# A change to a kernel

A Trainium2 kernel in Tile. Each change is traced through the code before it is run; then its result is given, and at the end why.

## The inputs

From the reference program:

~~~python
D_MODEL = 1024
BATCH = 1
SEQ = 512
DEPTH = 2
GRID_W = 64
CTX_LEN = 256
EPS = 1e-6
NA_HEADS = 8
NA_HEAD_DIM = 64
NA_WIDTH = NA_HEADS * NA_HEAD_DIM
NA_WIN_R = 8
NA_WIN_C = 16
NA_QBLOCK_C = 16
NA_KBAND_C = NA_QBLOCK_C + NA_WIN_C
POOL_WINDOWS = (2, 4, 8, 16)
POOL_GROUP = 128
POOL_WIDTH = POOL_GROUP * len(POOL_WINDOWS)
MLA_HEADS = 8
MLA_NOPE = 64
MLA_ROPE = 32
MLA_V = 64
MLA_Q_RANK = 512
MLA_KV_RANK = 256
MLA_QBLOCK = 128
ROPE_BASE = 10000.0
N_BRANCH = 3
BRANCH_W = 512
D_FF = 2816
CONV_W = 3
IN_SIZES = (NA_WIDTH, NA_WIDTH, NA_WIDTH, POOL_WIDTH, MLA_Q_RANK, MLA_KV_RANK, MLA_ROPE, N_BRANCH * D_MODEL)
IN_COLS = 3 * NA_WIDTH + POOL_WIDTH + MLA_Q_RANK + MLA_KV_RANK + MLA_ROPE + N_BRANCH * D_MODEL
kernel_name = 'hybrid_dit_na_pool_mla_block'
_drawn_inputs = setup_inputs
def setup_inputs(seed: int = 0) -> dict:
    key = jax.random.key(seed)
    ks = jax.random.split(key, 24)
    f32 = jnp.float32
    def nrm(k, shape, s):
        return jax.random.normal(k, shape, f32) * s
    def gain(k, n):
        return 1.0 + 0.05 * jax.random.normal(k, (DEPTH, n), f32)
    return {
        'x': nrm(ks[0], (BATCH, SEQ, D_MODEL), 1.0),
        'c': nrm(ks[1], (BATCH, D_MODEL), 1.0),
        'ctx': nrm(ks[2], (BATCH, CTX_LEN, D_MODEL), 1.0),
        'c_ctx': nrm(ks[3], (D_MODEL,), 1.0),
        'w_ada': nrm(ks[4], (DEPTH, D_MODEL, 6 * D_MODEL), 0.5 * D_MODEL ** -0.5),
        'b_ada': nrm(ks[5], (DEPTH, 6 * D_MODEL), 0.02),
        'norm_pre1': gain(ks[6], D_MODEL),
        'norm_post1': gain(ks[7], D_MODEL),
        'norm_pre2': gain(ks[8], D_MODEL),
        'norm_post2': gain(ks[9], D_MODEL),
        'w_in': nrm(ks[10], (DEPTH, D_MODEL, IN_COLS), D_MODEL ** -0.5),
        'na_rpb': nrm(ks[11], (DEPTH, NA_HEADS, 2 * NA_WIN_R - 1, 2 * NA_WIN_C - 1), 0.1),
        'pool_w': nrm(ks[12], (DEPTH, len(POOL_WINDOWS), POOL_GROUP, POOL_GROUP), POOL_GROUP ** -0.5),
        'pool_scale': 1.0 + 0.1 * jax.random.normal(ks[13], (DEPTH, POOL_WIDTH), f32),
        'mla_q_norm': gain(ks[14], MLA_Q_RANK),
        'w_uq': nrm(ks[15], (DEPTH, MLA_Q_RANK, MLA_HEADS * (MLA_NOPE + MLA_ROPE)), MLA_Q_RANK ** -0.5),
        'mla_kv_norm': gain(ks[16], MLA_KV_RANK),
        'w_ukv': nrm(ks[17], (DEPTH, MLA_KV_RANK, MLA_HEADS * (MLA_NOPE + MLA_V)), MLA_KV_RANK ** -0.5),
        'w_branch': nrm(ks[18], (DEPTH, N_BRANCH, BRANCH_W, D_MODEL), BRANCH_W ** -0.5),
        'w_o': nrm(ks[19], (DEPTH, D_MODEL, D_MODEL), D_MODEL ** -0.5),
        'w_up': nrm(ks[20], (DEPTH, D_MODEL, 2 * D_FF), D_MODEL ** -0.5),
        'conv_w': nrm(ks[21], (DEPTH, CONV_W, 2 * D_FF), CONV_W ** -0.5),
        'conv_b': nrm(ks[22], (DEPTH, 2 * D_FF), 0.02),
        'w_down': nrm(ks[23], (DEPTH, D_FF, D_MODEL), D_FF ** -0.5),
    }
def setup_inputs(seed=0):
    import zlib
    import numpy as np
    out = dict(_drawn_inputs(seed))
    spreads = {}
    factors = {'norm_post1': 2.743,
     'norm_post2': 2.789,
     'na_rpb': 8.0,
     'mla_q_norm': 8.0,
     'mla_kv_norm': 8.0,
     'conv_b': 5.55}
    for name, (base, spread) in spreads.items():
        noise = np.random.default_rng([zlib.crc32(name.encode()), seed]).standard_normal(out[name].shape)
        drawn = base * np.exp(spread * noise) if base else spread * noise
        out[name] = jnp.asarray(drawn.astype(out[name].dtype))
    for name, factor in factors.items():
        out[name] = (out[name] * factor).astype(out[name].dtype)
    return out
~~~

## The kernel

This version passes the check below. Parts that the changes do not touch are left out, as marked.

~~~python
import math
from contextlib import ExitStack
import concourse.bass as bass
import concourse.tile as tile
from concourse import mybir
from concourse.masks import make_identity
F32 = mybir.dt.float32
F32R = mybir.dt.float32r
AF = mybir.ActivationFunctionType
ALU = mybir.AluOpType
AX = mybir.AxisListType
PSUM = bass.MemoryType.PSUM
DRAM = bass.MemoryType.DRAM
D = 1024
KD = 8
SX = 512
SC = 256
NL = 2
EPS = 1e-6
FF = 2816
NFT = FF // 128
NEG = -1.0e30
HP = 100
BC = 704
PACE0, PACE1 = 12000.0, 6000.0
POOL_NORM = ()
# ... lines 27 to 33 stand in the diff
NWIN = 47
BIAS_OF_BLOCK = (0, 1, 1, 2)
BAND0 = (0, 8, 24, 32)
class Need:
    def __init__(self, reads=(), takes=(), at=0.0):
        self.reads, self.takes, self.at = reads, takes, at
class Sched:
    HOP = 230.0
    SLACK = 1500.0
    def __init__(self):
        self.t = 0.0
        self.ready, self.last, self.slots, self.slot_of = {}, {}, {}, {}
        self.busy = {}
        self.npool, self.by = 0, {}
        self.back, self.end = None, 0.0
    def pool(self, pool, bufs):
        return _Pool(self, pool, bufs)
    def took(self, key, bufs, name):
        sl = self.slots.setdefault(key, [])
        war = 0.0
        if len(sl) >= bufs:
            old = min(sl, key=lambda x: self.last.get(x, 0.0))
            sl.remove(old)
            war = self.last.get(old, 0.0)
        sl.append(name)
        self.ready[name] = self.last[name] = war
    def free_at(self, key, bufs):
        sl = self.slots.get(key, [])
        return 0.0 if len(sl) < bufs else min(self.last.get(x, 0.0) for x in sl) + self.HOP
    def put(self, eng, start, dur):
        q = self.busy.setdefault(eng, [])
        while len(q) > 40:
            q.pop(0)
        lo = q[0][0] if q else 0.0
        start = max(start, lo)
        for n, (a, b) in enumerate(q):
            if start + dur <= a:
                q.insert(n, (start, start + dur))
                return start + dur
            start = max(start, b)
        q.append((start, start + dur))
        return start + dur
    def op(self, eng, dur, outs, ins, late=0.0):
        t = 0.0
        for x in ins + outs:
            if x in self.ready:
                t = max(t, self.ready[x] + (120.0 if self.by.get(x) == eng else 200.0))
        e = self.end = self.put(eng, t, dur)
        for x in ins + outs:
            if x in self.ready:
                self.last[x] = max(self.last[x], e)
        for x in outs:
            if x in self.ready:
                self.ready[x], self.by[x] = e + late, eng
    def pe(self, dur, out, ins):
        for x in ins:
            if x in self.ready:
                self.t = max(self.t, self.ready[x] + self.HOP)
        if out in self.ready:
            self.t = max(self.t, self.ready[out])
        self.t += dur
        for x in ins + [out]:
            if x in self.ready:
                self.last[x] = max(self.last[x], self.t)
        if out in self.ready:
            self.ready[out], self.by[out] = self.t, "T"
    def when(self, w):
        t = w.at
        for x in w.reads:
            t = max(t, self.ready.get(x.name, 0.0) + self.HOP + self.SLACK)
        for p, tag, bufs in w.takes:
            t = max(t, p.free_at(tag, bufs))
        return t
    def step(self, u):
        w = next(u[3])
        u[2] = w if callable(w) or isinstance(w, Need) else self.t + w
    def run(self, gens):
        live = [[p, n, 0.0, g] for n, (p, g) in enumerate(gens)]
        while live:
            best = None
            for u in live + ([self.back] if self.back else []):
                w = u[2]
                if callable(w):
                    if not w():
                        continue
# ... lines 119 to 142 left out
class _Pool:
    def __init__(self, sch, pool, bufs):
        self.sch, self.pool, self.bufs = sch, pool, bufs
        sch.npool += 1
        self.id = sch.npool
    def tile(self, shape, dt, tag=None, bufs=None, name=None):
        kw = {} if bufs is None else {"bufs": bufs}
        t = self.pool.tile(shape, dt, tag=tag or name, name=name, **kw)
        self.sch.took((self.id, tag or name), bufs or self.bufs, t.name)
        return t
    def free_at(self, tag, bufs):
        return self.sch.free_at((self.id, tag), bufs or self.bufs)
class _Eng:
# ... lines 156 to 158 left out
    def __getattr__(self, op):
        f = getattr(self.eng, op)
        def call(*a, **kw):
            r = f(*a, **kw)
            outs, ins, n, psum, ptr = [], [], 0, False, 0
            for k, v in list(enumerate(a)) + list(kw.items()):
                if hasattr(v, "shape") and hasattr(v, "name"):
                    (outs if k in ("out", "accum_out", 0) else ins).append(v.name)
                    m = 1
                    for d in v.shape[1:]:
# ... lines 169 to 172 left out
            if self.key == "D":
                self.sch.op("D", 4.0 * n * kw["out"].shape[0] / DRATE, outs, ins, 2000.0)
# ... lines 175 to 185 left out
class _NC:
    def __init__(self, sch, nc):
        self.vector = _Eng(sch, "V", nc.vector)
        self.scalar = _Eng(sch, "A", nc.scalar)
        self.gpsimd = _Eng(sch, "P", nc.gpsimd)
        self.sync = _Eng(sch, "D", nc.sync)
        self.tensor = nc.tensor
def body(tc, I, out):
    sch = Sched()
    nc = _NC(sch, tc.nc)
    es = ExitStack()
    def mm(out, lhsT, rhs, start, stop):
        n = 1
        for d in rhs.shape[1:]:
            n *= d
        sch.pe(max(n, 256) * 0.4167 + 2.5 if rhs.dtype == F32R else max(n, 16) * 1.667, out.name, [lhsT.name, rhs.name])
        nc.tensor.matmul(out=out, lhsT=lhsT, rhs=rhs, start=start, stop=stop)
    def tr(out, in_):
        sch.pe(109, out.name, [in_.name])
        nc.tensor.transpose(out=out, in_=in_, identity=ident)
    const = es.enter_context(tc.tile_pool(name="const", bufs=1))
    dram = es.enter_context(tc.tile_pool(name="dram", bufs=1, space=DRAM))
    wp = sch.pool(es.enter_context(tc.tile_pool(name="wp", bufs=1)), 1)
    sm = es.enter_context(tc.tile_pool(name="sm", bufs=8))
    ad = es.enter_context(tc.tile_pool(name="ad", bufs=1))
    psum = {}
    pes = [ExitStack()]
    def psum_pools(name, nmm, n1):
        pes[0].close()
        pes[0] = ExitStack()
        psum["mm"] = sch.pool(pes[0].enter_context(tc.tile_pool(name="mm" + name, bufs=nmm, space=PSUM, reuse_waits="tile")), nmm)
        if n1:
            psum["p1"] = sch.pool(pes[0].enter_context(tc.tile_pool(name="p1" + name, bufs=n1, space=PSUM, reuse_waits="tile")), n1)
    class _P:
        def __init__(self, k):
            self.k = k
        def tile(self, *a, **kw):
            return psum[self.k].tile(*a, **kw)
        def free_at(self, tag, bufs):
            return psum[self.k].free_at(tag, bufs)
    pmm, ps1 = _P("mm"), _P("p1")
    MM, P1 = (pmm, "mm", None), (ps1, "p1", None)
    psum_pools("h", 3, 2)
    man = ExitStack()
    man.enter_context(tc.manual_schedule(engines={mybir.EngineType.PE}))
    ident = const.tile([128, 128], F32, name="ident")
    make_identity(tc.nc, ident)
    ones = const.tile([128, 128], F32, name="ones")
    nc.vector.memset(ones, 1.0)
    sel = const.tile([128, 4], F32, name="sel")
    nc.vector.memset(sel, 0.0)
    nc.vector.memset(sel[:, 0:1], 1.0)
    nc.vector.memset(sel[:, 3:4], 1.0)
    mhalf = const.tile([128, 8], F32, name="mhalf")
    nc.vector.memset(mhalf, -0.5)
    rope_c = const.tile([128, 768], F32, name="rope_c")
    xs = [dram.tile([SX, D], F32, name=f"xs{i}") for i in range(3)]
    cs = [dram.tile([SC, D], F32, name=f"cs{i}") for i in range(2)]
    moda = [dram.tile([2, 6 * D], F32, name=f"moda{i}") for i in range(NL)]
    accd = [dram.tile([8, 128, 768], F32, name=f"accd{i}") for i in range(NL)]
    gated = [dram.tile([8, 128, 768], F32, name=f"gated{i}") for i in range(NL)]
    cnt = {"lo": 0}
    def split(src, n, hi, lo, eng=None, scale=None):
        if scale is not None:
            nc.scalar.activation(out=hi, in_=src, func=AF.Copy, scale=scale)
            nc.vector.scalar_tensor_tensor(out=lo, in0=src, scalar=scale, in1=hi.bitcast(F32),
                                           op0=ALU.mult, op1=ALU.subtract)
            return
        nc.scalar.copy(out=hi, in_=src)
        cnt["lo"] += 1
        e = eng or (nc.gpsimd if cnt["lo"] % 3 == 0 else nc.vector)
        e.tensor_sub(out=lo, in0=src, in1=hi.bitcast(F32))
    class W:
        def __init__(self, src, shape, scale=None):
            self.src, self.shape, self.scale = src, shape, scale
            self.raw = self.w = None
            self.n = 1
            for s_ in shape:
                self.n *= s_
        def dma(self):
# ... lines 266 to 277 stand in the diff
                else:
                    r = lambda t: t[:, :n].rearrange("p (a k c) -> p a k c", a=self.shape[0], k=self.shape[1])
                self.w, self.whi, self.wlo = (r(hi), r(lo)), hi, lo
            return self.w
    def dense(tasks):
        ws = []
        for w, _ in tasks:
            if w is not None and w not in ws:
                ws.append(w)
        pos = {id(w): n for n, w in enumerate(ws)}
        def ahead(n):
            for m in range(n, min(n + 2, len(ws))):
                ws[m].dma()
            if n < len(ws):
                ws[n].prep()
        ahead(0)
        seen = set()
        for w, g in tasks:
            if w is not None:
                w.prep()
                if id(w) not in seen:
                    seen.add(id(w))
                    ahead(pos[id(w)] + 1)
                yield Need([w.whi, w.wlo], [MM])
            yield from g(w.w if w is not None else None)
    def parts(T):
        return [(0, SX), (SX, T)] if T > SX else [(0, T)]
    def mm3(ps, w, mov, nk, T):
        (wh, wl), (mh, ml) = w, mov
        n = 0
        for k in range(nk):
            for ww, mv in ((wh, ml), (wh, mh), (wl, mh)):
                for a, b in parts(T):
                    mm(out=ps[:, a:b], lhsT=ww[:, k, :], rhs=mv[:, k, a:b], start=n == 0, stop=n == 3 * nk - 1)
                n += 1
            if k < nk - 1:
                yield 0
    def evac(ps, hi, lo, scale=None):
        if scale is None:
            nc.scalar.copy(out=hi, in_=ps)
            nc.vector.tensor_sub(out=lo, in0=ps, in1=hi.bitcast(F32))
        else:
            nc.scalar.activation(out=hi, in_=ps, func=AF.Copy if isinstance(scale, float) else AF.Identity, scale=scale)
            nc.vector.scalar_tensor_tensor(out=lo, in0=ps, scalar=scale, in1=hi.bitcast(F32),
                                           op0=ALU.mult, op1=ALU.subtract)
    def rstd_of(ss, ss2=None):
        r = sm.tile([128, 1], F32, tag="rstd", name="rstd")
        nc.gpsimd.tensor_scalar(out=r, in0=ss, scalar1=1.0 if ss2 is None else ss2, scalar2=D * EPS,
                                op0=ALU.mult if ss2 is None else ALU.add, op1=ALU.add)
        nc.gpsimd.tensor_tensor(out=r, in0=r, in1=mhalf[:, 0:1], op=ALU.pow)
        return r
    st = const.tile([128, 8, 2], F32, name="st")
    tch = sm.tile([128, 16], F32, tag="tch", bufs=2, name="tch")
    cin = sm.tile([128, 16], F32, tag="cin", bufs=1, name="cin")
    nc.sync.dma_start(out=cin, in_=I["c2"])
    nc.scalar.activation(out=tch, in_=cin, func=AF.Tanh, scale=0.5)
    nc.vector.scalar_tensor_tensor(out=tch, in0=tch, scalar=1.0, in1=cin, op0=ALU.add, op1=ALU.mult)
    nc.vector.tensor_scalar_mul(out=st.rearrange("p k s -> p (k s)"), in0=tch, scalar1=0.5)
    def ada_end(l, ch, ps, ns):
        sec, half = ch // 2, ch % 2
        gain = {1: "norm_pre1", 2: "norm_post1", 4: "norm_pre2", 5: "norm_post2"}.get(sec)
        cols = slice(ch * 512, (ch + 1) * 512)
        bt = ad.tile([2, 512], F32, tag="adab", bufs=1, name="adab")
        nc.sync.dma_start(out=bt, in_=I["b_ada2"][l, :, cols])
        rt = ad.tile([2, 512], F32, tag="adar", bufs=1, name="adar")
        nc.vector.tensor_add(out=rt, in0=ps[0:2, :], in1=bt)
        if gain is not None:
            gt = ad.tile([2, 512], F32, tag="adag", bufs=1, name="adag")
            nc.sync.dma_start(out=gt, in_=I[gain][l, :, half * 512:(half + 1) * 512])
            nc.gpsimd.tensor_scalar(out=gt, in0=gt, scalar1=32.0, scalar2=None, op0=ALU.mult)
            add = 1.0 if sec in (1, 4) else 0.0
            nc.vector.scalar_tensor_tensor(out=rt, in0=rt, scalar=add, in1=gt, op0=ALU.add, op1=ALU.mult)
        nc.sync.dma_start(out=moda[l][0:ns, cols], in_=rt[0:ns])
    def ada_raw(l, ch, q):
        raw = wp.tile([128, 1024], F32, tag="raw", bufs=3, name="rawa")
        nc.sync.dma_start(out=raw, in_=I["w_ada"][l, ch, q])
        return raw
    def ada_back(items, pace):
        for l, ch, ns in items:
            accs = [ad.tile([128, 512], F32, tag="adacc", bufs=2, name="adacc") for _ in range(ns)]
            for q in range(4):
                raw = ada_raw(l, ch, q)
                yield Need([raw])
                for k in (2 * q, 2 * q + 1):
                    w = raw[:, (k % 2) * 512:(k % 2 + 1) * 512]
                    for s in range(ns):
                        sc = st[:, k, s:s + 1]
# ... lines 365 to 372 left out
            for s in range(ns):
                mm(out=ps[0:2, :], lhsT=sel[:, 2 * s:2 * s + 2], rhs=accs[s], start=s == 0, stop=s == ns - 1)
# ... lines 375 to 391 left out
            ps = ps1.tile([128, 512], F32, tag="p1", name="hps")
            for k in range(4):
                tr(ps[:, k * 128:(k + 1) * 128], t[:, (4 * g + k) * 128:(4 * g + k + 1) * 128])
            pv = ps.rearrange("p (k c) -> p k c", k=4)
            evac(pv, hhi[:, 4 * g:4 * g + 4, tt * 128:(tt + 1) * 128], hlo[:, 4 * g:4 * g + 4, tt * 128:(tt + 1) * 128])
    def softmax_tail(P, n, s):
        r = sm.tile([128, 1], F32, tag="rs", name="rs")
        nc.vector.reciprocal(out=r, in_=s)
        nc.vector.tensor_scalar_mul(out=P[:, :n], in0=P[:, :n], scalar1=r)
    def transpose_n(P, n):
        ps = ps1.tile([128, 512], F32, tag="p1", name="tps")
        for i in range(n):
            tr(ps[:, i * 128:(i + 1) * 128], P[:, i * 128:(i + 1) * 128])
        return ps
    def first2(w0, w1, mov, T, dst):
        ws = (w0.prep(), w1.prep())
        for _ in ws:
            dst.append(pmm.tile([128, 1024], F32, tag="mm", name="f2ps"))
        bounds = [(a, a + 256) for a in range(0, T, 256)]
        n = [0, 0]
        for a, b in bounds:
            tts = range(a // 128, b // 128)
            yield lambda: all(t in tokens for t in tts)
            yield Need(at=max(tokens[t] for t in tts) + sch.HOP)
            for q in range(2):
                (wh, wl), (mh, ml) = ws[q], mov
                c = 0
                for k in range(8):
                    for ww, mv in ((wh, ml), (wh, mh), (wl, mh)):
                        mm(out=dst[q][:, a:b], lhsT=ww[:, k, :], rhs=mv[:, k, a:b], start=c == 0, stop=c == 23)
                        c += 1
                yield 0
    tokens = {}
    def token_chain(g, tt):
        yield from g
        tokens[tt] = sch.end
    SIDES = ("left", "right")
    hes = ExitStack()
    hp = hes.enter_context(tc.tile_pool(name="hp0", bufs=1, side="left", reuse_waits="tile"))
    hhi = hp.tile([128, KD, 768], F32R, tag="hhi", name="hhi")
    hlo = hp.tile([128, KD, 768], F32R, tag="hlo", name="hlo")
    f2 = []
    with tc.tile_pool(name="pre0", bufs=1, side="right", reuse_waits="tile") as pre:
        pre = sch.pool(pre, 1)
        sel34 = pre.tile([34, 2], F32, name="sel34")
        nc.vector.memset(sel34, 0.0)
        nc.vector.tensor_copy(out=sel34[0:2], in_=ident[0:2, 0:2])
        nc.vector.tensor_copy(out=sel34[32:34], in_=ident[32:34, 32:34])
        st34 = pre.tile([128, 8, 34], F32R, name="st34")
        nc.gpsimd.memset(st34.bitcast(F32), 0.0)
        nc.vector.tensor_copy(out=st34[:, :, 0:2], in_=st)
        nc.vector.tensor_sub(out=st34[:, :, 32:34], in0=st, in1=st34[:, :, 0:2].bitcast(F32))
        adac = pre.tile([128, 3, 8], F32, name="adac")
        nc.sync.dma_start(out=adac, in_=I["ada_c"])
        nc.vector.tensor_scalar(out=adac[:, 0], in0=adac[:, 0], scalar1=32.0, scalar2=None, op0=ALU.mult)
        nc.vector.tensor_scalar(out=adac[:, 1], in0=adac[:, 1], scalar1=1.0, scalar2=None, op0=ALU.add)
        NRAW = 5
        xnt = pre.tile([128, KD, 768], F32, tag="xnt", name="xnt")
        raws, xin = {}, {}
        def raw_load(n):
            if n < 16:
                raws[n] = pre.tile([128, 1024], F32, tag="raw0", bufs=NRAW, name="raw0")
                nc.sync.dma_start(out=raws[n], in_=I["w_ada0"][n // 2, n % 2])
        def x_load(i):
            xin[i] = pre.tile([128, D], F32, tag="xt", bufs=6, name="xt")
            src, r = (I["x"], i) if i < 4 else (I["ctx"], i - 4)
            nc.sync.dma_start(out=xin[i], in_=src[r * 128:(r + 1) * 128, :])
        w0 = [W(I["w_in"][0, W_U + 3 - n], (8, 128)) for n in range(2)]
        for f, n in START:
            (raw_load, x_load, lambda n: w0[n].dma())[f](n)
        ahl, evs, col = {}, {}, {}
        def x_prep(i):
            xt = xin[i]
            ss = sm.tile([128, 1], F32, tag="ss", name="ss")
            sq = pre.tile([128, D], F32, tag="sq", name="sq")
            nc.scalar.activation(out=sq, in_=xt, func=AF.Square, accum_out=ss)
            r = rstd_of(ss)
            nc.vector.tensor_scalar_mul(out=xt, in0=xt, scalar1=r)
        def x_turn(i):
# ... lines 471 to 481 stand in the diff
                ahl[n] = hi, lo
        def ada_mm(n):
            if n >= 16:
                return
            b, q = n // 2, n % 2
            if q == 0:
                evs[b] = [ps1.tile([128, 512], F32, tag="p1", name="adaps")]
# ... lines 489 to 508 stand in the diff
            for s in range(2):
                c = slice(0, SX) if s == 0 else slice(SX, 768)
                A, B = ab[:, s:s + 1], ab[:, 2 + s:3 + s]
                nc.scalar.activation(out=hhi[:, b, c], in_=xnt[:, b, c], func=AF.Identity, scale=A, bias=B)
                nc.vector.tensor_scalar(out=xnt[:, b, c], in0=xnt[:, b, c], scalar1=A, scalar2=B, op0=ALU.mult, op1=ALU.add)
                nc.vector.tensor_sub(out=hlo[:, b, c], in0=xnt[:, b, c], in1=hhi[:, b, c].bitcast(F32))
        def u_mm(b):
            if b == 0:
                f2.extend(pmm.tile([128, 1024], F32, tag="mm", name="f2ps") for _ in range(2))
            for c in (slice(0, SX), slice(SX, 768)):
                for q in range(2):
                    wh, wl = w0[q].prep()
                    for n, (ww, mv) in enumerate(((wh, hhi), (wl, hhi), (wh, hlo))):
                        mm(out=f2[q][:, c], lhsT=ww[:, b, :], rhs=mv[:, b, c], start=b + n == 0, stop=b + n == 9)
        ada_split(0)
# ... lines 524 to 556 stand in the diff
        last = l == NL - 1
        TA = 768
        TQ = SX if last else 768
        NTT = TQ // 128
        h = (hhi, hlo)
        sA, sB = SIDES if l == 0 else SIDES[::-1]
        def pool_(st_, name, side, bufs=1):
            return sch.pool(st_.enter_context(tc.tile_pool(name=f"{name}{l}", bufs=bufs, side=side, reuse_waits="tile")), bufs)
        def win(i, scale=None):
            return W(I["w_in"][l, i], (8, 128), scale)
        if l == 0:
            nc.sync.dma_start(out=rope_c, in_=I["rope_c"])
        gn = sm.tile([128, 10], F32, tag="gn", bufs=2, name="gn")
        nc.sync.dma_start(out=gn, in_=I["gains"][l])
        qn, kvn, pscale = gn[:, 0:4], gn[:, 4:6], gn[:, 6:10]
        nc.vector.tensor_scalar_mul(out=qn, in0=qn, scalar1=ATT_SCALE)
        def gate(w, tgt):
            ps = pmm.tile([128, 1024], F32, tag="mm", name="gps")
            yield from mm3(ps, w, h, 8, TQ)
            nc.scalar.activation(out=tgt, in_=ps[:, :TQ], func=AF.Tanh, scale=0.5)
        def branch(w, o, tg):
            ps = pmm.tile([128, 1024], F32, tag="mm", name="mps")
            yield from mm3(ps, w, o, 4, TQ)
            return nc.vector.scalar_tensor_tensor(out=tg, in0=tg, scalar=1.0, in1=ps[:, :TQ], op0=ALU.add, op1=ALU.mult)
        OFF = ((16, 0, SX), (16 + SX + 16, SX, SC))
        NP = 16 + SX + 16 + (SC + 16 if not last else 0)
        strs = OFF[:1] if last else OFF
        pbe = ExitStack()
        pb = pool_(pbe, "pb", sB)
        ophi = pb.tile([128, 4, TQ], F32R, tag="ophi", name="ophi")
        oplo = pb.tile([128, 4, TQ], F32R, tag="oplo", name="oplo")
        pool_d = {}
        def pool_u(g, ps=None):
            def run(w):
                p = ps
                if p is None:
                    p = pmm.tile([128, 1024], F32, tag="mm", name="ups")
                    yield from mm3(p, w, h, 8, TQ)
                eng = nc.vector if g > 1 else nc.gpsimd
                u = pb.tile([128, 816], F32, tag="u", bufs=2, name="u")
                eng.memset(u[:, :NP], 0.0)
                for o, t0, n in strs:
                    nc.scalar.copy(out=u[:, o:o + n], in_=p[:, t0:t0 + n])
                s = u
                for step in range(g + 1):
                    s2 = pb.tile([128, 816], F32, tag="s", bufs=2, name="s")
                    eng.memset(s2[:, 0:8], 0.0)
                    eng.memset(s2[:, NP - 8:NP], 0.0)
                    if step == 0:
                        eng.tensor_add(out=s2[:, 8:NP - 8], in0=s[:, 7:NP - 9], in1=s[:, 8:NP - 8])
                    else:
                        q = 1 << (step - 1)
                        eng.tensor_add(out=s2[:, 8:NP - 8], in0=s[:, 8 - q:NP - 8 - q], in1=s[:, 8 + q:NP - 8 + q])
                    s = s2
                ic = pb.tile([128, 768], F32, tag="ic", bufs=2, name="ic")
                nc.sync.dma_start(out=ic, in_=I["icnt"][g:g + 1, :].to_broadcast([128, 768]))
                dd = pb.tile([128, 768], F32, tag="dd", bufs=2, name="dd")
                for o, t0, n in strs:
                    nc.vector.tensor_mul(out=dd[:, t0:t0 + n], in0=s[:, o:o + n], in1=ic[:, t0:t0 + n])
                    nc.vector.tensor_sub(out=dd[:, t0:t0 + n], in0=dd[:, t0:t0 + n], in1=u[:, o:o + n])
                dh = pb.tile([128, 1, TQ], F32R, tag="dh", bufs=4, name="dh")
                dl = pb.tile([128, 1, TQ], F32R, tag="dl", bufs=4, name="dl")
                split(dd[:, :TQ], TQ, dh[:, 0], dl[:, 0], nc.vector)
                pwr = pb.tile([128, 128], F32, tag="pwr", bufs=4, name="pwr")
                nc.sync.dma_start(out=pwr, in_=I["pool_w"][l, g])
                pwh = pb.tile([128, 1, 128], F32R, tag="pwh", bufs=4, name="pwh")
                pwl = pb.tile([128, 1, 128], F32R, tag="pwl", bufs=4, name="pwl")
                split(pwr, 128, pwh[:, 0], pwl[:, 0], nc.vector)
                pool_d[g] = (pwh, pwl), (dh, dl)
            return run
        def pool_mix(g):
            def run(_):
                ps = pmm.tile([128, 1024], F32, tag="mm", name="pwps")
                yield from mm3(ps, *pool_d[g], 1, TQ)
                evac(ps[:, :TQ], ophi[:, g], oplo[:, g], pscale[:, g:g + 1])
            return run
        def blk(t):
            return t.rearrange("p (b r c) -> p b r c", b=8, r=8)
        def rowm(t):
            return t.rearrange("p (r b c) -> p b r c", b=8, r=8)
        def evac_na(ps, hi, lo, T):
            evac(rowm(ps[:, :SX]), blk(hi[:, :SX]), blk(lo[:, :SX]))
            if T > SX:
                evac(ps[:, SX:T], hi[:, SX:T], lo[:, SX:T])
        qkvt = {}
        def na_proj(p, which):
            def run(w):
                T = TQ if which == "q" else TA
                ps = pmm.tile([128, 1024], F32, tag="mm", name=which + "ps")
                yield from mm3(ps, w, h, 8, T)
                if which != "v":
                    hi = na.tile([128, 768], F32R, tag="qkv", bufs=10, name=which + "h")
                    lo = na.tile([128, 768], F32R, tag="qkv", bufs=10, name=which + "l")
                    evac_na(ps, hi, lo, T)
                    qkvt[p, which] = (hi, lo)
                    return
                v = na.tile([128, 768], F32, tag="qkv", bufs=10, name="v")
                nc.scalar.copy(out=blk(v[:, :SX]), in_=rowm(ps[:, :SX]))
                nc.scalar.copy(out=v[:, SX:], in_=ps[:, SX:TA])
                qkvt[p, "v"] = v
            return run
        def na_vt(p):
            def run(_):
# ... lines 660 to 663 left out
                for i0 in range(0, 10, 4):
# ... lines 665 to 668 left out
                    nc.scalar.copy(out=vt[:, i0:i0 + n, :], in_=tp[:, :n * 128].rearrange("p (k c) -> p k c", k=n))
# ... lines 670 to 674 left out
        def na_unit(p, e, j):
# ... lines 676 to 678 left out
            rows = slice(64 * e, 64 * e + 64)
# ... lines 680 to 687 left out
            for c0 in (0, 256):
                k0 = 8 * BAND0[j] if c0 == 0 else SX
                for n, (a, b) in enumerate(((0, 1), (0, 0), (1, 0))):
                    mm(out=S[:, c0:c0 + 256], lhsT=(qh, ql)[a][rows, 128 * j:128 * j + 128],
                       rhs=(kh, kl)[b][rows, k0:k0 + 256], start=n == 0, stop=n == 2)
# ... lines 693 to 708 left out
            nc.scalar.copy(out=PT, in_=tp)
            yield Need([PT])
            for i in range(4):
                iv = 2 * j + i if i < 2 else 6 + i
                mm(out=ops[rows, j * 128:(j + 1) * 128], lhsT=vt[:, iv, rows], rhs=PT[:, i * 128:(i + 1) * 128],
# ... lines 714 to 718 left out
        def na_ctx_unit(p, e):
# ... lines 720 to 722 left out
            rows = slice(64 * e, 64 * e + 64)
            S = ps1.tile([128, 512], F32, tag="p1", name="Sc")
            for qt in range(2):
                for n, (a, b) in enumerate(((0, 1), (0, 0), (1, 0))):
                    mm(out=S[:, qt * 256:(qt + 1) * 256], lhsT=(qh, ql)[a][rows, SX + qt * 128:SX + (qt + 1) * 128],
                       rhs=(kh, kl)[b][rows, SX:768], start=n == 0, stop=n == 2)
# ... lines 729 to 742 left out
            nc.scalar.copy(out=PT, in_=tp)
            yield Need([PT], [P1])
            opc = ps1.tile([128, 512], F32, tag="p1", name="opc")
            for qt in range(2):
                for i in range(2):
                    mm(out=opc[rows, qt * 128:(qt + 1) * 128], lhsT=vt[:, 8 + i, rows],
                       rhs=PT[:, (2 * qt + i) * 128:(2 * qt + i + 1) * 128], start=i == 0, stop=i == 1)
            evac(opc[rows, 0:256], nahi[rows, p, SX:768], nalo[rows, p, SX:768])
# ... lines 751 to 814 left out
        for p in range(4):
            us = [(e, j) for e in range(2) for j in range(4)] + ([] if last else [("c", 0), ("c", 1)])
            for e, j in us:
                units.append((p, (lambda p=p, j=j: na_ctx_unit(p, j)) if e == "c" else (lambda p=p, e=e, j=j: na_unit(p, e, j))))
        def stream():
            while units:
                p = units[0][0]
                if p not in ready:
                    yield lambda p=p: p in ready
                    continue
# ... lines 825 to 844 left out
        def kr_task(w):
            ps = pmm.tile([128, 1024], F32, tag="mm", name="krps")
# ... lines 847 to 853 left out
        def c_task(key, i, T):
            def run(w):
                ps = pmm.tile([128, 1024], F32, tag="mm", name="cps")
# ... lines 857 to 868 left out
        def c_norm1(key, nt, T):
            def run(_):
# ... lines 871 to 873 left out
                for i in range(nb):
                    mm(out=ps[:, i:i + 1], lhsT=tot[:, i * 128:(i + 1) * 128], rhs=ones[:, 0:1], start=True, stop=True)
# ... lines 876 to 880 left out
                for i in range(nb):
                    rb = cr.tile([128, 128], F32, tag="rb", bufs=6, name="rb")
                    nc.gpsimd.tensor_scalar(out=rb, in0=ones, scalar1=rc[:, i:i + 1], scalar2=None, op0=ALU.mult)
                    cst[key, "rb"].append(rb)
                yield 0
            return run
        def c_norm2(key, nt, T, gg, dh, dl):
            def run(_):
                nb = T // 128
                yield Need(cst[key, "rb"], [MM])
                rs = pmm.tile([128, 1024], F32, tag="mm", name="rsps")
                for i in range(nb):
                    mm(out=rs[:, i * 128:(i + 1) * 128], lhsT=cst[key, "rb"][i], rhs=ident, start=True, stop=True)
# ... lines 894 to 927 left out
        for e, ro in ((0, 64), (1, 32)):
            kk = krt[ro:ro + 32]
            nc.scalar.copy(out=Kt[e][0][ro:ro + 32], in_=kk)
            nc.vector.tensor_sub(out=Kt[e][1][ro:ro + 32], in0=kk, in1=Kt[e][0][ro:ro + 32].bitcast(F32))
        ml = pool_(mes, "ml", sB, 2)
        V = ml.tile([128, 6, 8, 128], F32R, tag="V", bufs=1, name="V")
        def v_task(w):
            wvh, wvl = w
            for tt in range(6):
                ps = ps1.tile([128, 512], F32, tag="p1", name="vps")
                n = 0
                for k in range(2):
                    for a, b in ((ckh, wvl), (ckh, wvh), (ckl, wvh)):
                        mm(out=ps, lhsT=a[:, k, tt * 128:(tt + 1) * 128], rhs=b[:, k, :], start=n == 0, stop=n == 5)
# ... lines 942 to 947 left out
        def piece(wk, mov, nk, a, b, res):
            yield Need((), [P1])
            ps = ps1.tile([128, 512], F32, tag="p1", name="pps")
            res.append(ps[:, :b - a])
            n = 0
            for k in range(nk):
                for ww, mv in ((0, 1), (0, 0), (1, 0)):
                    mm(out=res[-1], lhsT=wk[ww][:, k, :], rhs=mov[mv][:, k, a:b], start=n == 0, stop=n == 3 * nk - 1)
# ... lines 956 to 959 left out
        def rope_task(g):
            def run(w):
                rh = ml.tile([128, TQ], F32R, tag="rh", bufs=1, name="rh")
                rl = ml.tile([128, TQ], F32R, tag="rl", bufs=1, name="rl")
                for a, b in parts(TQ):
                    ts = []
                    for q, tab in enumerate((rope_c, rope_s)):
# ... lines 967 to 970 left out
                        ts.append(t[:, :b - a])
                    nc.gpsimd.tensor_add(out=ts[0], in0=ts[0], in1=ts[1])
                    nc.scalar.copy(out=rh[:, a:b], in_=ts[0])
# ... lines 974 to 976 left out
        def pair_task(p):
            def run(w):
                for key, mov, nk, k0, T in (("k", (ckh, ckl), 2, 4, TA), ("q", (cqh, cql), 4, 0, TQ)):
                    hi = ml.tile([128, T], F32R, tag=key + "h", bufs=1, name=key + "h")
                    lo = ml.tile([128, T], F32R, tag=key + "l", bufs=1, name=key + "l")
                    for a, b in parts(T):
                        r = []
                        yield from piece((w[0][:, k0:], w[1][:, k0:]), mov, nk, a, b, r)
                        evac(r[0], hi[:, a:b], lo[:, a:b])
                    staged[key] = (hi, lo)
# ... lines 987 to 1006 left out
        def scores(hd, qp, q2):
            e = hd % 2
            kr0, kr1 = KR[e]
            S = pmm.tile([128, 1024], F32, tag="mm", name="S")
            mx = sm.tile([128, 6], F32, tag="mx", name="mxm")
            P = ml.tile([128, 768], F32, tag="P", bufs=NP_, name="P")
            if q2 is not None:
                qs = slice(qp * 256 + q2 * 128, qp * 256 + (q2 + 1) * 128)
                for n, (a, b) in enumerate(((0, 1), (0, 0), (1, 0))):
                    for c0, c1 in ((0, SX), (SX, 768)):
                        mm(out=S[:, c0:c1], lhsT=Qt[e][a][kr0:kr1, qs], rhs=Kt[e][b][kr0:kr1, c0:c1], start=n == 0, stop=n == 2)
# ... lines 1018 to 1020 left out
            else:
                for z in range(2):
                    for n, (a, b) in enumerate(((0, 1), (0, 0), (1, 0))):
                        mm(out=S[:, z * 256:(z + 1) * 256], lhsT=Qt[e][a][kr0:kr1, SX + z * 128:SX + (z + 1) * 128],
# ... lines 1025 to 1044 left out
        def apply(hd, qp):
# ... lines 1046 to 1071 left out
            for i in range(nkt):
                for t in (pth, ptl):
                    mm(out=po[:, 0:256], lhsT=V[:, k0 + i, hd, :], rhs=t[:, i, :], start=n == 0, stop=n == 2 * nkt - 1)
                    n += 1
            o1 = ml.tile([128, 256], F32, tag="o1", bufs=1, name="o1")
            nc.scalar.copy(out=o1[0:64], in_=po[64:128, 0:256])
# ... lines 1078 to 1104 left out
        mhi = mt.tile([128, KD, 768], F32R, tag="mhi", name="mhi")
        mlo = mt.tile([128, KD, 768], F32R, tag="mlo", name="mlo")
# ... lines 1107 to 1109 left out
        for p in range(4):
            nc.scalar.copy(out=omhi[:, p], in_=om[:, p])
# ... lines 1112 to 1127 left out
        with tc.tile_pool(name=f"mg{l}", bufs=2, side=sB, reuse_waits="tile") as mg_:
            mg_ = sch.pool(mg_, 2)
            def mla_merge(d):
                def m(w):
# ... lines 1132 to 1139 left out
                    late.append((d, ac))
# ... lines 1141 to 1155 left out
        with tc.tile_pool(name=f"wo{l}", bufs=1, side=sA, reuse_waits="tile") as wo:
# ... lines 1157 to 1171 left out
            def wo_task():
                G = [load_mod(l, 2, s, wo, f"m2{s}") for s in range(NTT // 4 + (NTT % 4 > 0))]
                for hf in range(2):
# ... lines 1175 to 1179 left out
                    for tt in range(NTT):
                        ps = pmm.tile([128, 1024], F32, tag="mm", name="yps")
                        n = 0
                        for k in range(8):
                            for a, b in ((mhi, ws[k][1]), (mhi, ws[k][0]), (mlo, ws[k][0])):
                                mm(out=ps[:, 0:512], lhsT=a[:, k, tt * 128:(tt + 1) * 128], rhs=b,
# ... lines 1186 to 1211 left out
        def up_task(n):
            def run(w):
                if n < 2:
                    ps = f2[n]
                else:
                    ps = pmm.tile([128, 1024], F32, tag="mm", name="ffps")
# ... lines 1218 to 1237 left out
                for hf in range(2):
# ... lines 1239 to 1243 left out
                    wd.append((wh, wl))
                gts[it] = (gh, gl, wd)
            return run
        def down(tt, its, first):
            ps = pmm.tile([128, 1024], F32, tag="mm", name="dps")
            for hf in range(2):
                n = 0
                for it in its:
                    gh, gl, wd = gts[it]
                    for a, b in ((gh, wd[hf][1]), (gh, wd[hf][0]), (gl, wd[hf][0])):
                        mm(out=ps[:, hf * 512:(hf + 1) * 512], lhsT=a[:, tt * 128:(tt + 1) * 128], rhs=b,
# ... lines 1255 to 1257 left out
            if first:
                nc.scalar.copy(out=y[:, tt], in_=ps)
# ... lines 1260 to 1269 left out
        for gi, gs in enumerate(groups):
            its = list(range(it, it + gs))
            tasks += up[2 * it:2 * it + 2]
            if pend is not None:
                tasks.append((None, down_task(pend, pend[0] == 0)))
# ... lines 1275 to 1283 left out
        with tc.tile_pool(name=f"po{l}", bufs=1, side=sA, reuse_waits="tile") as po_:
# ... lines 1285 to 1288 left out
            def end_down():
                parts3 = {}
                def half(tt, hf, its):
                    if (tt, hf) not in parts3:
                        parts3[tt, hf] = pmm.tile([128, 1024], F32, tag="mm", name="dps")
                    ps = parts3[tt, hf]
                    for it in its:
                        gh, gl, wd = gts[it]
                        for n, (a, b) in enumerate(((gh, wd[hf][1]), (gh, wd[hf][0]), (gl, wd[hf][0]))):
                            mm(out=ps[:, 0:512], lhsT=a[:, tt * 128:(tt + 1) * 128], rhs=b,
# ... lines 1299 to 1347 left out
def _arrays(i):
# ... lines 1349 to 1370 left out
    rows = np.broadcast_to(r8, (8, 8))
    qr = np.concatenate([rows.ravel()] * 2)[:, None]
    kr_ = np.concatenate([rows.ravel()] * 4)[None, :]
# ... lines 1374 to 1377 left out
    for j in (0, 1, 3):
# ... lines 1379 to 1384 left out
        rp.append(padded[:, :, rr, rc].reshape(2, 8, 128, 256))
# ... lines 1386 to 1404 left out
    ab = lambda t: np.stack([t[..., :FF].reshape(t.shape[:-1] + (NFT, 128)), t[..., FF:].reshape(t.shape[:-1] + (NFT, 128))], -2)
    wu = ab(f["w_up"]).reshape(2, 8, 128, 44, 128)
    a["w_up"] = c(wu.transpose(0, 3, 2, 1, 4).reshape(2, 44, 128, 1024))
    cw = np.concatenate([f["conv_w"], f["conv_b"][:, None, :]], 1)
    a["conv"] = c(ab(cw).reshape(2, 4, 44, 128).transpose(0, 3, 2, 1))
# ... lines 1410 to 1421 left out
    for win in (2, 4, 8, 16):
        r = []
        for L in (SX, SC):
            tt = np.arange(L)
            r.append(1.0 / (np.clip(tt + win // 2, 0, L) - np.clip(tt - win // 2, 0, L)))
        ic.append(np.concatenate(r))
    a["icnt"] = c(np.stack(ic).astype(np.float32))
    return a
def kernel(**inputs):
# ... lines 1431 to 1435 left out
    for name, a in _arrays(inputs).items():
        arrays[f"in_{name}"] = a
        I[name] = nc.dram_tensor(f"in_{name}", a.shape, mybir.dt.from_np(a.dtype), kind="ExternalInput").ap()
# ... lines 1439 to 1443 left out
~~~

## The check

Each version is built for the chip and then run in the instruction-level simulator with its race detector on. The run must end, and the outputs must be finite and agree with the reference within bounds. A version can fail by a data race, a semaphore race, a deadlock, NaN or inf, wrong values, a read of memory that it has not written, or a refusal by the build. The simulator fills memory that was never written with NaN and refuses most reads of bytes that still belong to an earlier tile. Tile gives a tile its slot at its first write; tiles of one tag take their slots in the order in which the code first writes them, while other ready work may be reordered; a deadlock over slots is found when the kernel is built.

## Change 1, to the kernel above

~~~diff
--- before.py
+++ after.py
@@ -27,7 +27,8 @@
 KGAP = 800.0
 T_PRI, S_PRI, K_PRI = 2, 0, 1
 DRATE = 360.0
-APOOL = (1, 5, 9, 13)
+APOOL = (7, 9, 11, 13)
+NF, XDVE = 4, (1, 3, 5)
 START = [(0, 0), (1, 0), (0, 1), (1, 1), (1, 2), (1, 3), (1, 4), (1, 5), (0, 2), (2, 0), (0, 3), (2, 1), (0, 4)]
 ATT_SCALE = 96 ** -0.5
 W_Q, W_K, W_V, W_U, W_CQ, W_CKV, W_KR, W_G = 0, 4, 8, 12, 16, 20, 22, 23
@@ -266,12 +267,12 @@
             if self.raw is None:
                 self.raw = wp.tile([128, 1024], F32, tag="raw", bufs=3, name="raw")
                 nc.sync.dma_start(out=self.raw[:, :self.n], in_=self.src)
-        def prep(self):
+        def prep(self, pool=wp):
             if self.w is None:
                 self.dma()
                 n = self.n
-                hi = wp.tile([128, 1024], F32R, tag="whl", bufs=4, name="whi")
-                lo = wp.tile([128, 1024], F32R, tag="whl", bufs=4, name="wlo")
+                hi = pool.tile([128, 1024], F32R, tag="whl", bufs=4, name="whi")
+                lo = pool.tile([128, 1024], F32R, tag="whl", bufs=4, name="wlo")
                 split(self.raw[:, :n], n, hi[:, :n], lo[:, :n], scale=self.scale)
                 if len(self.shape) == 2:
                     r = lambda t: t[:, :n].rearrange("p (k c) -> p k c", k=self.shape[0])
@@ -471,11 +472,12 @@
             ps = pmm.tile([128, 1024], F32, tag="mm", name="xps")
             for k in range(KD):
                 tr(ps[:, k * 128:(k + 1) * 128], xin[i][:, k * 128:(k + 1) * 128])
-            nc.scalar.copy(out=xnt[:, :, i * 128:(i + 1) * 128], in_=ps.rearrange("p (k c) -> p k c", k=KD))
+            (nc.vector.tensor_copy if i in XDVE else nc.scalar.copy)(out=xnt[:, :, i * 128:(i + 1) * 128],
+                                                                     in_=ps.rearrange("p (k c) -> p k c", k=KD))
         def ada_split(n):
-            if n < 16:
-                hi = pre.tile([128, 1024], F32R, tag="ahl", bufs=8, name="ahi")
-                lo = pre.tile([128, 1024], F32R, tag="ahl", bufs=8, name="alo")
+            if 2 * NF <= n < 16:
+                hi = pre.tile([128, 1024], F32R, tag="ahl", bufs=6, name="ahi")
+                lo = pre.tile([128, 1024], F32R, tag="ahl", bufs=6, name="alo")
                 nc.scalar.copy(out=hi, in_=raws[n])
                 (nc.gpsimd if n in APOOL else nc.vector).tensor_sub(out=lo, in0=raws[n], in1=hi.bitcast(F32))
                 raw_load(n + NRAW)
@@ -489,20 +491,26 @@
             ps = evs[b][0]
             for kk in range(4):
                 k = 4 * q + kk
+                if b < NF:
+                    mm(out=ps[0:2, 0:256], lhsT=st[:, k, :], rhs=raws[n][:, kk * 256:(kk + 1) * 256], start=k == 0, stop=k == 7)
+                    continue
                 for x, w in enumerate(ahl[n]):
                     mm(out=ps[0:34, 0:256], lhsT=st34[:, k, :], rhs=w[:, kk * 256:(kk + 1) * 256],
                        start=k + x == 0, stop=k + x == 8)
+            if b < NF:
+                raw_load(n + NRAW)
             if q:
+                rows = 2 if b < NF else 34
                 ev = pre.tile([34, 256], F32, tag="ev", bufs=2, name="ev")
-                nc.vector.tensor_copy(out=ev, in_=ps[0:34, 0:256])
-                evs[b].append(ev)
+                nc.vector.tensor_copy(out=ev[0:rows], in_=ps[0:rows, 0:256])
+                evs[b].append(ev[0:rows])
         def column(b):
             if b >= KD:
                 return
             ps, ev = evs[b]
             for z in range(2):
-                mm(out=ps[:, 256 + 2 * z:258 + 2 * z], lhsT=ev[:, z * 128:(z + 1) * 128], rhs=sel34, start=True, stop=True)
-            ab = pre.tile([128, 4], F32, tag="ab", bufs=3, name="ab")
+                mm(out=ps[:, 256 + 2 * z:258 + 2 * z], lhsT=ev[:, z * 128:(z + 1) * 128], rhs=sel34[0:ev.shape[0]], start=True, stop=True)
+            ab = pre.tile([128, 4], F32, tag="ab", bufs=4, name="ab")
             nc.vector.tensor_scalar(out=ab[:, 0:2], in0=ps[:, 256:258], scalar1=adac[:, 1, b:b + 1],
                                     scalar2=adac[:, 0, b:b + 1], op0=ALU.add, op1=ALU.mult)
             nc.vector.tensor_scalar(out=ab[:, 2:4], in0=ps[:, 258:260], scalar1=adac[:, 2, b:b + 1], scalar2=None, op0=ALU.add)
@@ -524,33 +532,34 @@
         x_prep(0)
         ada_split(1)
         x_prep(1)
+        ada_mm(0)
         x_turn(0)
-        ada_mm(0)
         x_prep(2)
+        ada_mm(1)
         x_turn(1)
         x_prep(3)
-        ada_mm(1)
+        x_prep(4)
         x_turn(2)
+        x_turn(3)
+        column(0)
         ada_split(2)
-        x_prep(4)
-        x_turn(3)
-        ada_split(3)
         x_prep(5)
+        ada_mm(2)
         x_turn(4)
         x_turn(5)
-        column(0)
-        w0[0].prep()
-        ada_mm(2)
-        w0[1].prep()
+        ada_split(3)
+        ada_mm(3)
+        w0[0].prep(pre)
         ada_split(4)
-        ada_mm(3)
+        w0[1].prep(pre)
         ada_split(5)
+        column(1)
         for b in range(KD):
             ada_mm(2 * b + 4)
             ada_mm(2 * b + 5)
-            column(b + 1)
             ada_split(2 * b + 6)
             ada_split(2 * b + 7)
+            column(b + 2)
             u_mm(b)
     sch.background(ada_back([(0, ch, 2) for ch in range(4, 12)], PACE0))
     for l in range(NL):
~~~

### Trace

1. The diff, in order.
   - Constants: `APOOL` becomes (7, 9, 11, 13); `NF = 4` and `XDVE = (1, 3, 5)` are new.
   - `W.prep` gains `pool=wp`; the two `whl` tiles come from that pool.
   - `x_turn`: the copy from PSUM tile `xps` to `xnt` moves to VectorE for i in 1, 3, 5.
   - `ada_split`: works only for 8 <= n < 16; `ahl` goes from 8 to 6 buffers.
   - `ada_mm`: for b < 4, plain F32 matmuls of `st` by `raws[n]` into `ps[0:2, 0:256]`, with `raw_load(n + NRAW)` here; `ev` is written on 2 or 34 rows.
   - `column`: `sel34` is cut to the rows of `ev`; `ab` has 4 buffers.
   - Call order: `ada_mm`, `x_prep`, `x_turn`, `column` and `prep` calls move, and `column` runs two ahead in the loop.

2. `prep(pre)`. Inside the `with`, `pre` is the `_Pool` wrapper, so `pool.tile(..., tag="whl", bufs=4, name=...)` fits its signature. The two W objects take four slots of `whl` in `pre`, all written by `split` before `u_mm`, whose later `w0[q].prep()` returns the stored views. All printed readers lie inside the block, so no slot is reused under them.

3. Space. `pre` gains 4 x 4096 = 16384 bytes for `whl` and loses 2 x 4096 = 8192 from `ahl`. Printed tiles per partition: `hhi` and `hlo` 49152; `pre` with `xnt` 24576, `raw0` 20480, `xt` 24576, `sq` 4096, `ahl` 24576, `whl` 16384, `ev` 2048, `st34` 1088 and small tiles, about 117950; `wp` 12288 + 16384 = 28672; `const` about 4208; `ad` 10240. That is about 210200, plus small `sm` tiles, some on left-out lines, against about 212992 usable by the Trainium skill's SBUF page. The total cannot be closed from the print; it is tight but not shown to overflow.

4. The plain matmuls. `st[:, k, :]` is [128, 2] F32 and `raws[n][:, kk*256:(kk+1)*256]` is [128, 256] F32, so the output is [2, 256]. For q = 0, k runs 0 to 3; for q = 1, 4 to 7; start falls at k = 0 and stop at k = 7. Is `st` written under that name? Yes, by `tensor_scalar_mul(out=st.rearrange(...))`. The accumulation is complete before `ev[0:rows]` copies `ps[0:2, 0:256]`.

5. Rows of `ev`. For b = 0, `evs[0][1]` is `ev[0:2]`, so `column` uses lhsT [2, 128] and rhs `sel34[0:2]`, the 2x2 identity. Rows 2 to 33 of that slot stay unread. For b = 4 the full 34 rows are written and read. The suspicion of an unwritten row closes on `evs[b].append(ev[0:rows])`.

6. Raw loads. `START` loads n = 0 to 4. `ada_mm(0)` loads 5, `ada_mm(3)` loads 8, `ada_mm(7)` loads 12, `ada_split(8)` loads 13, `ada_split(10)` loads 15, and later calls pass 16 and do nothing. Each new `raw0` tile is written after the code's last read of the tile five before it, since for n < 8 the load stands after the matmuls of that n.

7. `ahl` order. Trip b = 1 calls `ada_split(8)` and `ada_split(9)`; trip b = 2 calls `ada_mm(8)` and `ada_mm(9)` first. Four tiles per pair of n with six slots: tiles of 10 and 11 follow the matmuls of 8 and 9 in code, so the slots come free. The last trips pass 16 and return.

8. PSUM tag `p1` has two slots. `evs[0]` is last used in `column(0)`, `evs[1]` in `column(1)`, and `evs[2]` first written by `ada_mm(4)` after both. For b = 2, `ada_mm(4), ada_mm(5), column(2)` stand in one trip, and so on to `column(7)` in trip 5. At most two are live. `mm` has three slots: two become `f2` in trip 0, after all six `x_turn` calls, so no slot wait closes on itself.

9. VectorE copy in `x_turn`. It reads F32 from PSUM and writes F32 to SBUF; one PSUM input is allowed, and the shapes match [128, 8, 128].

10. The moved `column(0)`: which bytes does it read, and who wrote them? The tail of `column` follows its last diff line directly: `for s in range(2): c = slice(0, SX) if s == 0 else slice(SX, 768)`, then `nc.scalar.activation(out=hhi[:, b, c], in_=xnt[:, b, c], ...)`, and an in-place `tensor_scalar` on `xnt[:, b, c]`. So `column(0)` reads `xnt[:, 0, 0:512]` and `xnt[:, 0, 512:768]`.
   `x_turn(i)` is the writer: `xnt[:, :, i*128:(i+1)*128]`. Columns 512:640 need i = 4 and 640:768 need i = 5.
   The new sequence is `x_turn(0)`, `x_turn(1)`, `x_turn(2)`, `x_turn(3)`, `column(0)`, `ada_split(2)`, `x_prep(5)`, `ada_mm(2)`, `x_turn(4)`, `x_turn(5)`. The old one had `column(0)` after `x_turn(5)`.

11. Could dependency tracking put the writes first? Tile orders accesses by the code's order: an earlier read against a later write becomes write-after-read, so `x_turn(4)` is held behind `column(0)`. No other printed line writes `xnt`; the tile has one buffer and no memset. Hence for s = 1 the activation reads 256 columns of `xnt[:, 0]` that nothing has written, on every schedule. Its result would go to `hhi[:, 0, 512:768]` and on into `u_mm(0)` as NaN. `column(1)` and later calls stand after `x_turn(5)` and are sound.

12. Weighing. The tight space of step 3 is possible but not shown. The read in step 10 is certain and comes first in the run: unwritten bytes of `xnt` are consumed before any NaN reaches an output. The forecast is a read of never-written memory, with NaN as the symptom that may be named instead.

Verdict before the run: it reads memory that it has not written, or goes out of bounds (chance of passing: 3 in 100).

### Result

The version read memory that it had not written, or went out of bounds.

~~~text
RuntimeError: Attempt to read data for sbuf tensor xnt_129 (id: 19) accessed memory that's uninitialized
~~~

## Trying a fix

Steps 10 and 11 found this fault: `xnt_129` in the message is the tile `xnt`, and its uninitialized bytes fit columns 512:768 of block 0, which `column(0)` reads before `x_turn(4)` and `x_turn(5)`. The call has to follow `x_turn(5)`; `column(1)` and later calls already do.

~~~diff
--- before.py
+++ after.py
@@ -542,5 +542,4 @@
         x_turn(2)
         x_turn(3)
-        column(0)
         ada_split(2)
         x_prep(5)
@@ -548,4 +547,5 @@
         x_turn(4)
         x_turn(5)
+        column(0)
         ada_split(3)
         ada_mm(3)
~~~

All six `x_turn` calls now write `xnt` before any `column` reads it. `evs[0]` and `evs[1]` fill the two `p1` slots, and `evs[2]` comes only after `column(0)`; the two `ev` slots hold in the same way. The message came from a run, so the build had already accepted the space, and nothing is added to it. What remains is a fault later in the run that the first one hid, perhaps in a left-out use of `w0`; that weighs little. Chance of passing: 89 in 100.

The patched version passed the check.

The run confirms that moving `column(0)` behind `x_turn(5)` cures the fault and that no hidden one fails this check; the patched version was not run on a chip. "The call has to follow `x_turn(5)`" is too strong: only the s = 1 pass of the tail, which reads `xnt[:, 0, 512:768]`, has to. The patch gives up the early place of the call's matmuls, of its `ab` arithmetic and of its s = 0 pass, and keeps the rest of the change. No other printed call needs mending.

## Why change 1 failed

Most reads of a tile need an earlier write in the code's order, the activation's read of `xnt` here among them; the rule comes from the code and the message. Tile keeps that order of accesses, so a writer that stands later waits for the read. Before the change, all six `x_turn` calls stood ahead of `column(0)`, which protected its unchanged tail.

A chip's results would be wrong (not run): columns 512 to 767 of block 0 in `hhi` and `hlo` would hold values made from stale bytes, no printed line rewrites them before `u_mm(0)`, and the context columns come out wrong.

The trace in hindsight. Steps 10 and 11 decided it.

Step 11 has one false phrase: "No other printed line writes `xnt`". The in-place `tensor_scalar(out=xnt[:, b, c], ...)` writes it too, as step 10 itself says; it comes after the read, so the finding stands.

The message settles the open space doubt of step 3: the kernel got past the build and into the simulator, and the patched version passed with the same tiles. That step rested on left-out `sm` tiles. The failing run stopped at the read, so the NaN in `u_mm(0)` was never reached.

To carry over. When a call moves ahead of loop-like steps that fill a shared tile slice by slice, list every slice the call reads, including its unchanged tail, and check that each slice's writer still stands earlier in the code.
